# A change to a kernel

A Trainium2 kernel in Tile. Each change is traced through the code before it is run; then its result is given, and at the end why.

## The inputs

From the reference program:

~~~python
D_MODEL = 1024
BATCH = 1
SEQ = 256
DEPTH = 1
CHUNK = 64
MEM_LEN = 256
Q_BLOCK = 128
EPS = 1e-6
RET_HEADS = 4
RET_DK = D_MODEL // RET_HEADS
RET_DV = 2 * RET_DK
RET_THETA_BASE = 10000.0
DIFF_HEADS = 8
DIFF_DK = D_MODEL // (2 * DIFF_HEADS)
DIFF_DV = 2 * DIFF_DK
ROPE_THETA = 500000.0
ROT_DIM = DIFF_DK // 4
LAMBDA_INIT_SCALE = 0.1
MEM_HEADS = 4
MEM_DH = D_MODEL // MEM_HEADS
D_FF = 2816
N_BRANCHES = 3
RET_QK_W = RET_HEADS * RET_DK
RET_V_W = RET_HEADS * RET_DV
DIFF_QK_W = DIFF_HEADS * 2 * DIFF_DK
DIFF_V_W = DIFF_HEADS * DIFF_DV
MEM_Q_W = MEM_HEADS * MEM_DH
GATE_W = N_BRANCHES * D_MODEL
IN_SPLITS = (RET_QK_W, RET_QK_W, RET_V_W, RET_V_W, DIFF_QK_W, DIFF_QK_W, DIFF_V_W, MEM_Q_W, GATE_W)
D_IN = int(sum(IN_SPLITS))
IN_OFFSETS = tuple(int(o) for o in np.cumsum(IN_SPLITS)[:-1])
kernel_name = "hybrid_retention_diffattn_memory_macaron"
~~~

The reference program's inputs, by name, type and shape:

~~~text
x: float32 [1, 256, 1024]
mem: float32 [1, 256, 1024]
positions: int32 [1, 256]
ffn1_norm: float32 [1, 1024]
ffn1_w_gate: float32 [1, 1024, 2816]
ffn1_w_up: float32 [1, 1024, 2816]
ffn1_w_down: float32 [1, 2816, 1024]
mix_norm: float32 [1, 1024]
w_in: float32 [1, 1024, 13312]
b_gate: float32 [1, 3072]
ret_w_o: float32 [1, 2048, 1024]
diff_q_norm: float32 [1, 64]
diff_k_norm: float32 [1, 64]
diff_lambda_q1: float32 [1, 64]
diff_lambda_k1: float32 [1, 64]
diff_lambda_q2: float32 [1, 64]
diff_lambda_k2: float32 [1, 64]
diff_subln: float32 [1, 128]
diff_w_o: float32 [1, 1024, 1024]
mem_norm: float32 [1, 1024]
mem_w_kv: float32 [1, 1024, 2048]
mem_q_norm: float32 [1, 256]
mem_k_norm: float32 [1, 256]
mem_w_o: float32 [1, 1024, 1024]
w_out: float32 [1, 1024, 1024]
ffn2_norm: float32 [1, 1024]
ffn2_w_gate: float32 [1, 1024, 2816]
ffn2_w_up: float32 [1, 1024, 2816]
ffn2_w_down: float32 [1, 2816, 1024]
final_norm: float32 [1, 1024]
~~~

## The kernel

This version passes the check below.

~~~python
import math
from contextlib import ExitStack, nullcontext
import numpy as np
import concourse.bass as bass
import concourse.tile as tile
from concourse import mybir
from concourse.masks import make_identity
from concourse._compat import with_exitstack
F32 = mybir.dt.float32
F32R = mybir.dt.float32r
I32 = mybir.dt.int32
AF = mybir.ActivationFunctionType
ALU = mybir.AluOpType
AX = mybir.AxisListType.X
PSUM = bass.MemoryType.PSUM
P = 128
D = 1024
S = 256
NT = S // P
KT = D // P
FF = 2816
NPAIR = FF // 256
EPS = 1e-6
RH, RDK, RDV = 4, 256, 512
DH, DDK, DDV = 8, 64, 128
MH, MDH = 4, 256
ROT = 16
CHUNK = 64
LAM_INIT = 0.8 - 0.6 * math.exp(-0.0)
O_RQ, O_RK, O_RV, O_RG = 0, 1024, 2048, 4096
O_DQ, O_DK, O_DV, O_MQ, O_G = 6144, 7168, 8192, 9216, 10240
NEG = -1e30
LEAD = S + 1 + 512
WARM = 10
MAGIC = 12582912.0
TWO_PI = 2.0 * math.pi
def _pieces():
    out, rest = [], TWO_PI
    for step in (2.0 ** -8, 2.0 ** -19, 2.0 ** -30):
        c = math.floor(rest / step) * step
        out.append(c)
        rest -= c
    out.append(rest)
    return out
C1, C2, C3, C4 = _pieces()
@with_exitstack
def layer_kernel(ctx, tc, a):
    nc = tc.nc
    V, A, G, T = nc.vector, nc.scalar, nc.gpsimd, nc.tensor
    keep = tc.keep_in_program_order
    cp = ctx.enter_context(tc.tile_pool(name="cp", bufs=1))
    gp = ctx.enter_context(tc.tile_pool(name="gp", bufs=12))
    wp = ctx.enter_context(tc.tile_pool(name="wp", bufs=3))
    tp = ctx.enter_context(tc.tile_pool(name="tp", bufs=14))
    sp = ctx.enter_context(tc.tile_pool(name="sp", bufs=24))
    pp = ctx.enter_context(tc.tile_pool(name="pp", bufs=4, space=PSUM))
    cnt = [0]
    def nm(s):
        cnt[0] += 1
        return f"{s}_{cnt[0]}"
    def big(shape, dt=F32, n="g"):
        return gp.tile([P] + shape, dt, tag="g", name=nm(n))
    def mid(shape, dt=F32, n="t"):
        return tp.tile([P] + shape, dt, tag="t", name=nm(n))
    def small(n, nme="s"):
        return sp.tile([P, n], F32, tag="s", name=nm(nme))
    def const(shape, n, dt=F32):
        return cp.tile([P] + shape, dt, tag=n, name=n)
    def psj(shape):
        return pp.tile([P] + shape, F32, tag="pj", name=nm("pj"))
    def psa(shape):
        return pp.tile([P] + shape, F32, tag="at", name=nm("at"))
    lanes = []
    def tick():
        for lane in list(lanes):
            if next(lane, None) is None:
                lanes.remove(lane)
    def start(*gens):
        def chain():
            for g in gens:
                for _ in g:
                    yield 1
        lanes.append(chain())
    def finish():
        while lanes:
            tick()
    def wchunk(w, k0, kt, n0, n, deint=False, parts=1):
        shape = [kt, n]
        raw = wp.tile([P] + shape, F32, tag="raw", name=nm("raw"))
        hi = wp.tile([P] + shape, F32R, tag="hi", name=nm("hi"))
        lo = wp.tile([P] + shape, F32R, tag="lo", name=nm("lo"))
        src = w[k0 * P:(k0 + kt) * P, n0:n0 + n].rearrange("(k p) n -> p k n", p=P)
        step = kt // parts
        for q in range(parts):
            c = slice(q * step, (q + 1) * step)
            nc.sync.dma_start(raw[:, c, :], src[:, c, :])
        for q in range(parts):
            c = slice(q * step, (q + 1) * step)
            rv, hv, lv = raw[:, c, :], hi[:, c, :], lo[:, c, :]
            hb = hv.bitcast(F32)
            if deint:
                rv = rv.rearrange("p k (i e) -> p k e i", e=2)
                hv, lv, hb = (v.rearrange("p k (e i) -> p k e i", e=2) for v in (hv, lv, hb))
            A.copy(hv, rv)
            h = step // 2
            for e in (slice(0, h), slice(h, step)):
                V.tensor_sub(lv[:, e], rv[:, e], hb[:, e])
        return hi, lo
    class Pair:
        def __init__(self, n):
            self.t = [big([KT // 2, 2, S], F32R, n) for _ in range(2)]
        def both(self, k):
            return self.t[k // 4][:, k % 4, :, :]
        def part(self, i, k0, k1):
            return self.t[k0 // 4][:, k0 % 4:(k1 - 1) % 4 + 1, i, :]
        def hi(self, k0, k1):
            return self.part(0, k0, k1)
        def lo(self, k0, k1):
            return self.part(1, k0, k1)
        def h(self, k):
            return self.t[k // 4][:, k % 4, 0, :]
        def l(self, k):
            return self.t[k // 4][:, k % 4, 1, :]
    def mm_s(ps, w, xT, ks=(0, KT), first=True, last=True, turns=True):
        hi, lo = w
        k0, k1 = ks
        def upper(nt):
            for k in range(k0, k1):
                T.matmul(ps[nt], hi[:, k, nt * P:(nt + 1) * P], xT.both(k), start=(first and k == k0), stop=False,
                         skip_group_check=True)
        def lower(nt):
            for k in range(k0, k1):
                T.matmul(ps[nt][:, 0, :], lo[:, k, nt * P:(nt + 1) * P], xT.h(k), start=False,
                         stop=(last and k == k1 - 1), skip_group_check=True)
        for f, nt in ((upper, 0), (lower, 0), (upper, 1), (lower, 1)) if turns else (
                (upper, 0), (upper, 1), (lower, 0), (lower, 1)):
            f(nt)
    def joined(ps):
        o = mid([2, S], F32, "jo")
        for nt in range(2):
            A.copy(o[:, nt, :], ps[nt][:, 1, :])
            V.tensor_add(o[:, nt, :], ps[nt][:, 0, :], o[:, nt, :])
        return o
    def mm_b(ps, w, xT, t, k0, kt, first, last, c0=0, n=512):
        hi, lo = w
        tk = slice(t * P, (t + 1) * P)
        c = slice(c0, c0 + n)
        for k in range(kt):
            T.matmul(ps, xT.h(k0 + k)[:, tk], hi[:, k, c], start=(first and k == 0), stop=False)
            T.matmul(ps, xT.l(k0 + k)[:, tk], hi[:, k, c], start=False, stop=False)
        for k in range(kt):
            T.matmul(ps, xT.h(k0 + k)[:, tk], lo[:, k, c], start=False, stop=(last and k == kt - 1))
    def mm3(o, terms):
        n = 3 * len(terms)
        i = 0
        for ah, al, bh, bl in terms:
            for l, r in ((ah, bh), (ah, bl), (al, bh)):
                T.matmul(o, l, r, start=(i == 0), stop=(i == n - 1))
                i += 1
    def proj_b(w, n0, xT):
        ps = [psj([512]) for _ in range(NT)]
        for half in range(2):
            wc = wchunk(w, half * 4, 4, n0, 512)
            for t in range(NT):
                mm_b(ps[t], wc, xT, t, half * 4, 4, half == 0, half == 1)
            if half == 0:
                tick()
        return ps
    def proj_s(w, n0, xT, deint=False, alloc=None):
        ps = [(alloc or psj)([2, S]) for _ in range(2)]
        wc = wchunk(w, 0, KT, n0, 256, deint)
        mm_s(ps, wc, xT, turns=alloc is not None)
        return joined(ps)
    st = {}
    expo = const([8], "expo")
    def pow_rstd(ms, n, out=None):
        r = small(n, "rstd") if out is None else out
        G.tensor_tensor(r, ms, expo[:, :n], ALU.pow)
        return r
    def rstd_of(ss, n, count, out=None):
        ms = small(n, "ms")
        V.tensor_scalar(ms, ss, 1.0 / count, EPS, ALU.mult, ALU.add)
        return pow_rstd(ms, n, out)
    def rows_to_free(r, alloc):
        dg = mid([NT, P], F32, "dg")
        ps = alloc([S])
        for t in range(NT):
            st["dg"] = V.tensor_scalar_mul(dg[:, t, :], ident, r[:, t:t + 1]).ins
            keep(T.matmul(ps[:, t * P:(t + 1) * P], ones, dg[:, t, :], start=True, stop=True))
        rb = mid([S], F32, "rb")
        V.tensor_copy(rb, ps)
        return rb
    def split_gain(src, col, hi, lo):
        i = A.activation(hi, src, AF.Copy, scale=col)
        return i, V.scalar_tensor_tensor(lo, src, col, hi.bitcast(F32), ALU.mult, ALU.subtract)
    NCOL = a["cols"].shape[1]
    vcol = const([NCOL], "vcol")
    A.preload_act_table(AF.Silu)
    G_MQ, G_MK, G_SUB, G_DQ, G_MIX, G_MEM, G_F2 = 0, 2, 4, 5, 7, 15, 23
    def col(i):
        return vcol[:, i:i + 1]
    ident = const([P], "ident")
    ones = const([P], "ones")
    def transpose(out, in_):
        T.transpose(out, in_, ident)
    lead = [big([2, LEAD], F32, "lead") for _ in range(KT // 2)]
    lsrc = a["lead"].rearrange("p (k c) -> p k c", c=LEAD)
    cut = S + 1 + 256
    nc.sync.dma_start(lead[0][:, 0, 0:cut], lsrc[:, 0, 0:cut])
    nc.sync.dma_start(lead[0].rearrange("p k c -> p (k c)")[:, cut:], a["lead"][:, cut:2 * LEAD])
    for k in (2, 3):
        nc.sync.dma_start(lead[1][:, k - 2, :], lsrc[:, k, :])
    for q in (2, 3):
        nc.sync.dma_start(lead[q], lsrc[:, 2 * q:2 * q + 2, :])
    V.memset(ones, 1.0)
    V.memset(expo, -0.5)
    warm = psa([P])
    for i in range(WARM):
        T.matmul(warm, ones, ones, start=True, stop=True)
    make_identity(nc, ident)
    def split_rows(xr, g0):
        p = Pair("xp")
        for k in range(KT):
            split_gain(xr[:, k, :], col(g0 + k), p.h(k), p.l(k))
        return p
    class Hidden:
        def __init__(self, hi, lo):
            self.hi, self.lo = hi, lo
        def h(self, k):
            return self.hi[:, k, :]
        def l(self, k):
            return self.lo[:, k, :]
    def ffn(xT, w, rb, hooks, first, alloc, end=None):
        wg, wu, wd = w
        acc = []
        state = {}
        def hidden(sg, av):
            rv = state["rb"].unsqueeze(1).broadcast_to([P, 2, S])
            V.tensor_mul(sg, sg, rv)
            A.activation(sg, sg, AF.Silu)
            V.tensor_mul(av, av, sg)
            ah = mid([2, S], F32R, "ah")
            al = mid([2, S], F32R, "al")
            A.copy(ah, av)
            V.tensor_sub(al, av, ah.bitcast(F32))
            return Hidden(ah, al)
        def gate_up(j, alloc=None):
            return proj_s(wg, j * 256, xT, alloc=alloc), proj_s(wu, j * 256, xT, alloc=alloc)
        raw = [first, gate_up(1, alloc)]
        state["rb"] = rb()
        ready = [hidden(*p) for p in raw]
        for j in range(NPAIR):
            aT = ready.pop(0)
            if j in hooks:
                hooks[j]()
            if j == 0:
                with tc.issue_after(st["dg"]):
                    ready.append(hidden(*gate_up(j + 2)))
            elif j + 2 < NPAIR:
                ready.append(hidden(*gate_up(j + 2)))
            wc = wchunk(wd, 2 * j, 2, 0, D)
            if j == 0:
                acc = [[psa([512]) for _ in range(2)] for _ in range(NT)]
            if end and j == NPAIR - 2:
                held = wc, aT
                continue
            if end and j == NPAIR - 1:
                for t, c0, n in end:
                    ps = acc[t][c0 // 512][:, 0:n] if c0 % 512 == 0 else psj([n])
                    fresh = c0 % 512 != 0
                    mm_b(ps, *held, t, 0, 2, fresh, False, c0, n)
                    mm_b(ps, wc, aT, t, 0, 2, False, True, c0, n)
                acc.append(ps)
                continue
            for t in range(NT):
                for hf in range(2):
                    mm_b(acc[t][hf], wc, aT, t, 0, 2, j == 0, j == NPAIR - 1, hf * 512)
        return acc
    def resid(x, acc, t, hf, scale=0.5):
        c = slice(hf * 512, (hf + 1) * 512)
        return V.scalar_tensor_tensor(x[:, t, c], acc[t][hf], scale, x[:, t, c], ALU.mult, ALU.add)
    rows = const([288], "rows")
    gqk = const([2], "gqk")
    nlam = const([1], "nlam")
    cosT = const([2, S], "cosT")
    sinT = const([2, S], "sinT")
    dtab = const([NT, 2, 2, ROT], "dtab")
    rinv = const([1], "rinv")
    dinv = const([8], "dinv")
    dgain = rows[:, 0:32].rearrange("p (i d) -> p i d", d=ROT)
    lamr = rows[:, 32:288].rearrange("p (i d) -> p i d", d=DDK)
    def vcols():
        keep(G.dma_start(vcol, a["cols"]))
        keep(V.tensor_scalar_mul(col(G_SUB), col(G_SUB), 1.0 - LAM_INIT))
        keep(V.memset(vcol[0:ROT, G_DQ:G_DQ + 2], 1.0))
        keep(V.memset(vcol[64:64 + ROT, G_DQ:G_DQ + 2], 1.0))
        keep(V.tensor_mul(gqk, vcol[:, G_MQ:G_MQ + 2], vcol[:, G_MK:G_MK + 2]))
    def sincos(ang, n, cos_out, sin_out):
        n0 = mid([n], F32, "n0")
        n1 = mid([n], F32, "n1")
        n2 = mid([n], F32, "n2")
        def turns():
            V.tensor_scalar(n0, ang, 1.0 / TWO_PI, MAGIC, ALU.mult, ALU.add)
            V.tensor_scalar_sub(n0, n0, MAGIC)
        def take(*terms):
            for m, c in terms:
                V.scalar_tensor_tensor(ang, m, -c, ang, ALU.mult, ALU.add)
        turns()
        V.tensor_scalar_add(n2, n0, MAGIC * 2.0 ** 20)
        V.tensor_scalar_sub(n2, n2, MAGIC * 2.0 ** 20)
        V.tensor_sub(n0, n0, n2)
        V.tensor_scalar_add(n1, n0, MAGIC * 2.0 ** 12)
        V.tensor_scalar_sub(n1, n1, MAGIC * 2.0 ** 12)
        take((n2, C1), (n2, C2), (n1, C1), (n1, C2), (n2, C3))
        turns()
        take((n0, C1), (n0, C2), (n1, C3), (n2, C4), (n0, C3), (n1, C4), (n0, C4))
        turns()
        take((n0, C1), (n0, C2), (n0, C3 + C4))
        lim = 3.1415925
        V.tensor_scalar(ang, ang, lim, -lim, ALU.min, ALU.max)
        A.activation(sin_out, ang, AF.Sin)
        V.tensor_scalar_mul(n0, ang, -1.0)
        V.tensor_max(ang, ang, n0)
        V.tensor_scalar(ang, ang, -1.0, math.pi / 2, ALU.mult, ALU.add)
        A.activation(cos_out, ang, AF.Sin)
    def tables_ret():
        pi = mid([S], I32, "pi")
        keep(G.dma_start(pi, a["positions"].partition_broadcast(P)))
        keep(G.dma_start(rinv, a["c_rinv"]))
        keep(G.dma_start(dinv, a["c_dinv"].partition_broadcast(P)))
        keep(G.dma_start(rows[:, 0:288], a["rows"].partition_broadcast(P)))
        ang = mid([S], F32, "ang")
        V.tensor_copy(ang, pi)
        V.tensor_scalar_mul(ang, ang, rinv)
        sincos(ang, S, cosT[:, 0, :], sinT[:, 0, :])
        V.tensor_copy(cosT[:, 1, :], cosT[:, 0, :])
        V.tensor_scalar_mul(sinT[:, 1, :], sinT[:, 0, :], -1.0)
    def tables_diff():
        pc = small(2, "pc")
        pci = const([2], "pci", I32)
        keep(G.dma_start(pci, a["positions"].rearrange("(t p) -> p t", p=P)))
        V.tensor_copy(pc, pci)
        ang2 = small(16, "ang2")
        for t in range(NT):
            V.tensor_scalar_mul(ang2[:, t * 8:(t + 1) * 8], dinv, pc[:, t:t + 1])
        cs = small(16, "cs")
        sn = small(16, "sn")
        sincos(ang2, 16, cs, sn)
        for t in range(NT):
            for i in range(2):
                c8 = cs[:, t * 8:(t + 1) * 8]
                s8 = sn[:, t * 8:(t + 1) * 8]
                V.tensor_mul(dtab[:, t, i, 0, 0:8], c8, dgain[:, i, 0:8])
                V.tensor_mul(dtab[:, t, i, 0, 8:16], c8, dgain[:, i, 8:16])
                V.scalar_tensor_tensor(dtab[:, t, i, 1, 0:8], s8, -1.0, dgain[:, i, 8:16], ALU.mult, ALU.mult)
                V.tensor_mul(dtab[:, t, i, 1, 8:16], s8, dgain[:, i, 0:8])
    def lam():
        pr = mid([2, DDK], F32, "pr")
        V.tensor_mul(pr, lamr[:, 0:4:2, :], lamr[:, 1:4:2, :])
        sm = small(2, "sm")
        V.reduce_sum(sm, pr, axis=AX)
        A.activation(sm, sm, AF.Exp)
        V.tensor_sub(nlam, sm[:, 1:2], sm[:, 0:1])
        V.tensor_scalar_add(nlam, nlam, -LAM_INIT)
    x = big([NT, D], F32, "x")
    def first_ffn1():
        pg, pu = ([psa([2, S]) for _ in range(2)] for _ in range(2))
        xT = Pair("xp")
        w = [[wp.tile([P, KT // 2, 512], F32R, tag=n, name=nm(n)) for n in ("hi", "lo")] for _ in range(2)]
        def split_w(k, c):
            hi, lo = (v[:, k % 4, c] for v in w[k // 4])
            raw = lead[k // 2][:, k % 2, S + 1:][:, c]
            keep(A.copy(hi, raw))
            keep(V.tensor_sub(lo, raw, hi.bitcast(F32)))
        def mm(ps, k, c0):
            hi, lo = (v[:, k % 4, c0:c0 + 256] for v in w[k // 4])
            for nt in range(2):
                T.matmul(ps[nt], hi[:, nt * P:(nt + 1) * P], xT.both(k), start=(k == 0), stop=False,
                         skip_group_check=True)
            for nt in range(2):
                T.matmul(ps[nt][:, 0, :], lo[:, nt * P:(nt + 1) * P], xT.h(k), start=False, stop=(k == KT - 1),
                         skip_group_check=True)
        for k in range(KT):
            blk = lead[k // 2][:, k % 2, :]
            for i in split_gain(blk[:, 0:S], blk[:, S:S + 1], xT.h(k), xT.l(k)):
                keep(i)
            for c in ((slice(0, 256), slice(256, 512)) if k == 0 else (slice(0, 512),)):
                split_w(k, c)
            mm(pg, k, 0)
            mm(pu, k, 256)
        st["xT"] = xT
        return joined(pg), joined(pu)
    def stats1():
        xv = a["x"].rearrange("(t p) d -> p t d", p=P)
        for t in range(NT):
            nc.sync.dma_start(x[:, t, :], xv[:, t, :])
        return token_rstd(psa, "half1")
    def token_rstd(alloc, name, behind=None):
        ss = small(NT, "ss")
        j = big([NT, D], F32, "sq")
        with tc.issue_after(behind) if behind else nullcontext():
            for t in range(NT):
                A.activation(j[:, t, :], x[:, t, :], AF.Square, accum_out=ss[:, t:t + 1])
        r = rstd_of(ss, NT, D)
        rb = rows_to_free(r, alloc)
        st[name] = const([NT], name)
        V.tensor_scalar_mul(st[name], r, 0.5)
        return rb
    def mem_load():
        mt = big([KT, S], F32, "memT")
        nc.sync.dma_start(mt, a["memT"].rearrange("(k p) t -> p k t", p=P))
        m = big([NT, D], F32, "mem")
        nc.sync.dma_start(m, a["mem"].rearrange("(t p) d -> p t d", p=P))
        st["mem"], st["mt"] = m, mt
    def mem_norm():
        m = st["mem"]
        ss = small(NT, "ss")
        for t in range(NT):
            A.activation(m[:, t, :], m[:, t, :], AF.Square, accum_out=ss[:, t:t + 1])
        memr = const([NT], "memr")
        rstd_of(ss, NT, D, out=memr)
        memr2 = const([NT], "memr2")
        V.tensor_mul(memr2, memr, memr)
        st["memr"], st["memr2"] = memr, memr2
        st["memT"] = split_rows(st["mt"], G_MEM)
    hooks = {1: vcols, 2: tables_ret, 3: tables_diff, 5: mem_load, 7: mem_norm}
    w1s = (a["ffn1_w_gate"], a["ffn1_w_up"], a["ffn1_w_down"])
    pgu = first_ffn1()
    acc = ffn(st["xT"], w1s, stats1, hooks, pgu, psj)
    hT = Pair("hp")
    def mix_norm():
        xs = big([NT, D], F32, "xs")
        for t in range(NT):
            for hf in range(2):
                resid(x, acc, t, hf, st["half1"][:, t:t + 1])
            ss = small(1, "ss")
            A.activation(xs[:, t, :], x[:, t, :], AF.Square, accum_out=ss)
            r = rstd_of(ss, 1, D)
            V.tensor_scalar_mul(xs[:, t, :], x[:, t, :], r)
        lam()
        yield 1
        yield 1
        for q in range(4):
            ps = psa([2, S])
            for k in range(2):
                for t in range(NT):
                    transpose(ps[:, k, t * P:(t + 1) * P], xs[:, t, (2 * q + k) * P:(2 * q + k + 1) * P])
            for k in range(2):
                kk = 2 * q + k
                split_gain(ps[:, k, :], col(G_MIX + kk), hT.h(kk), hT.l(kk))
            if q == 1:
                yield 1
    start(mix_norm())
    tick()
    memT = st["memT"]
    w_in = a["w_in"]
    w_kv = a["mem_w_kv"]
    def group_stats(ps, ss, n, width):
        for i in range(n):
            j = mid([width], F32, "junk")
            A.activation(j, ps[:, i * width:(i + 1) * width], AF.Square, accum_out=ss[:, i:i + 1])
    mk = big([NT, D], F32, "mk")
    mkh = big([MH, 2, S], F32R, "mkh")
    mkl = big([MH, 2, S], F32R, "mkl")
    def mem_kT():
        yield 1
        yield 1
        for h in range(MH):
            ps = psa([2, S])
            for d in range(2):
                for t in range(NT):
                    transpose(ps[:, d, t * P:(t + 1) * P], mk[:, t, h * MDH + d * P:h * MDH + (d + 1) * P])
            for d in range(2):
                split_gain(ps[:, d, :], gqk[:, d:d + 1], mkh[:, h, d, :], mkl[:, h, d, :])
            yield 1
    for b in range(2):
        ps = proj_b(w_kv, b * 512, memT)
        for t in range(NT):
            ss = small(2, "ss")
            group_stats(ps[t], ss, 2, MDH)
            V.tensor_scalar_mul(ss, ss, st["memr2"][:, t:t + 1])
            r = rstd_of(ss, 2, MDH)
            V.tensor_scalar_mul(r, r, st["memr"][:, t:t + 1])
            for i in range(2):
                c = slice(b * 512 + i * MDH, b * 512 + (i + 1) * MDH)
                V.tensor_scalar_mul(mk[:, t, c], ps[t][:, i * MDH:(i + 1) * MDH], r[:, i:i + 1])
        tick()
    start(mem_kT())
    mvh = big([NT, D], F32R, "mvh")
    mvl = big([NT, D], F32R, "mvl")
    for b in range(2):
        ps = proj_b(w_kv, D + b * 512, memT)
        for t in range(NT):
            c = slice(b * 512, (b + 1) * 512)
            split_gain(ps[t], st["memr"][:, t:t + 1], mvh[:, t, c], mvl[:, t, c])
        tick()
    def diff_nat(off, which):
        nat = big([NT, D], F32, "dn")
        for b in range(2):
            ps = proj_b(w_in, off + b * 512, hT)
            for t in range(NT):
                sq = mid([512], F32, "sq")
                A.activation(sq, ps[t], AF.Square)
                ss = small(8, "ss")
                V.reduce_sum(ss, sq.rearrange("p (g d) -> p g d", d=DDK), axis=AX)
                r = rstd_of(ss, 8, DDK)
                V.tensor_mul(
                    nat[:, t, b * 512:(b + 1) * 512].rearrange("p (g d) -> p g d", d=DDK),
                    ps[t].rearrange("p (g d) -> p g d", d=DDK),
                    r.unsqueeze(2).broadcast_to([P, 8, DDK]),
                )
            tick()
        return nat
    def diff_T(nat, which, oT):
        for t in range(NT):
            v = nat[:, t, :].rearrange("p (g d) -> p g d", d=DDK)
            t1 = mid([16, ROT], F32, "r1")
            t2 = mid([16, ROT], F32, "r2")
            ca = dtab[:, t, which, 0, :].unsqueeze(1).broadcast_to([P, 16, ROT])
            sa = dtab[:, t, which, 1, 0:8].unsqueeze(1).broadcast_to([P, 16, 8])
            sb = dtab[:, t, which, 1, 8:16].unsqueeze(1).broadcast_to([P, 16, 8])
            V.tensor_mul(t1, v[:, :, 0:ROT], ca)
            V.tensor_mul(t2[:, :, 0:8], v[:, :, 8:16], sa)
            V.tensor_mul(t2[:, :, 8:16], v[:, :, 0:8], sb)
            V.tensor_add(v[:, :, 0:ROT], t1, t2)
        yield 1
        yield 1
        for h2 in range(DH // 2):
            ps = psa([2, S])
            for i in range(2):
                for t in range(NT):
                    transpose(ps[:, i, t * P:(t + 1) * P], nat[:, t, (2 * h2 + i) * P:(2 * h2 + i + 1) * P])
            V.tensor_scalar_mul(oT[:, 2 * h2:2 * h2 + 2, :], ps, col(G_DQ + which))
            if h2 == 1:
                yield 1
    dqn = diff_nat(O_DQ, 0)
    dqT = big([DH, S], F32, "dqT")
    start(diff_T(dqn, 0, dqT))
    dkn = diff_nat(O_DK, 1)
    dkT = big([DH, S], F32, "dkT")
    start(diff_T(dkn, 1, dkT))
    mqn = {}
    mss = const([NT * MH], "mss")
    mrq = const([NT * MH], "mrq")
    for b in range(2):
        ps = proj_b(w_in, O_MQ + b * 512, hT)
        for t in range(NT):
            group_stats(ps[t], mss[:, t * MH + 2 * b:t * MH + 2 * b + 2], 2, MDH)
            mqn[b, t] = mid([512], F32, "mq")
            V.tensor_copy(mqn[b, t], ps[t])
        tick()
    mo = Pair("mo")
    def mem_head(h):
        ps = psa([2, S])
        for d in range(2):
            for t in range(NT):
                c = (h % 2) * MDH + d * P
                transpose(ps[:, d, t * P:(t + 1) * P], mqn[h // 2, t][:, c:c + P])
        qh = mid([2, S], F32R, "qh")
        ql = mid([2, S], F32R, "ql")
        A.copy(qh, ps)
        V.tensor_sub(ql, ps, qh.bitcast(F32))
        yield 1
        ps = psa([NT, S])
        for t in range(NT):
            c = slice(t * P, (t + 1) * P)
            mm3(ps[:, t, :], [(qh[:, d, c], ql[:, d, c], mkh[:, h, d, :], mkl[:, h, d, :]) for d in range(2)])
        mx = small(2, "mx")
        V.reduce_max(mx, ps, axis=AX)
        nb = small(2, "nb")
        sums = small(2, "sums")
        e = mid([NT, S], F32, "e")
        for t in range(NT):
            sc = mrq[:, t * MH + h:t * MH + h + 1]
            V.scalar_tensor_tensor(nb[:, t:t + 1], mx[:, t:t + 1], -1.0, sc, ALU.mult, ALU.mult)
            A.activation(e[:, t, :], ps[:, t, :], AF.Exp, bias=nb[:, t:t + 1], scale=sc,
                         accum_out=sums[:, t:t + 1])
        rs = small(2, "rs")
        V.reciprocal(rs, sums)
        for t in range(NT):
            V.tensor_scalar_mul(e[:, t, :], e[:, t, :], rs[:, t:t + 1])
        yield 1
        pt = psa([2, S])
        for m in range(2):
            for t in range(NT):
                transpose(pt[:, m, t * P:(t + 1) * P], e[:, t, m * P:(m + 1) * P])
        eh = mid([2, S], F32R, "eh")
        el = mid([2, S], F32R, "el")
        A.copy(eh, pt)
        V.tensor_sub(el, pt, eh.bitcast(F32))
        yield 1
        po = psa([2, S])
        for d in range(2):
            c = slice(h * MDH + d * P, h * MDH + (d + 1) * P)
            mm3(po[:, d, :], [(mvh[:, m, c], mvl[:, m, c], eh[:, m, :], el[:, m, :]) for m in range(2)])
        hs = mo.hi(2 * h, 2 * h + 2)
        A.copy(hs, po)
        V.tensor_sub(mo.lo(2 * h, 2 * h + 2), po, hs.bitcast(F32))
    rstd_of(mss, NT * MH, MDH, out=mrq)
    V.tensor_scalar_mul(mrq, mrq, 1.0 / math.sqrt(MDH))
    def wait(n):
        for _ in range(n):
            yield 1
    for h in range(MH):
        start(wait(h), mem_head(h))
    dv = big([NT, D], F32, "dv")
    for b in range(2):
        ps = proj_b(w_in, O_DV + b * 512, hT)
        for t in range(NT):
            A.copy(dv[:, t, b * 512:(b + 1) * 512], ps[t])
        tick()
    do = Pair("do")
    def diff_pair(hp):
        heads = (2 * hp, 2 * hp + 1)
        sums = small(8, "sums")
        es = []
        for i, h in enumerate(heads):
            e = []
            s = [psa([3, P]) for _ in range(2)]
            def score(r, t):
                pr = slice(r * 64, (r + 1) * 64)
                keep(T.matmul(s[r][:, t:2 * t + 1, :], dqT[pr, h, t * P:(t + 1) * P], dkT[pr, h, 0:(t + 1) * P],
                              start=True, stop=True))
            score(1, 0)
            with tc.high_priority():
                score(0, 0)
                score(1, 1)
                score(0, 1)
            mx = small(6, "mx")
            for r in range(2):
                V.memset(s[r][0:64, 0:3:2, 64:128], NEG)
                V.reduce_max(mx[:, 3 * r:3 * r + 3], s[r], axis=AX)
            V.tensor_max(mx[:, 1:6:3], mx[:, 1:6:3], mx[:, 2:6:3])
            V.tensor_scalar_mul(mx, mx, -0.125)
            for r in range(2):
                w = mid([3, P], F32, "e")
                A.activation(w[:, 0, :], s[r][:, 0, :], AF.Exp, bias=mx[:, 3 * r:3 * r + 1], scale=0.125,
                             accum_out=sums[:, 2 * i + r:2 * i + r + 1])
                A.activation(w[:, 1:3, :], s[r][:, 1:3, :], AF.Exp, bias=mx[:, 3 * r + 1:3 * r + 2], scale=0.125,
                             accum_out=sums[:, 4 + 2 * i + r:5 + 2 * i + r])
                e.append(w)
            es.append(e)
            yield 1
        rs = small(8, "rs")
        V.reciprocal(rs, sums)
        cf = small(4, "cf")
        V.tensor_mul(cf, rs[:, 1:8:2], sums[:, 0:8:2])
        V.tensor_scalar_mul(cf, cf, nlam)
        for i in range(2):
            e, w = es[i]
            V.scalar_tensor_tensor(e[:, 0, :], w[:, 0, :], cf[:, i:i + 1], e[:, 0, :], ALU.mult, ALU.add)
            V.scalar_tensor_tensor(e[:, 1:3, :], w[:, 1:3, :], cf[:, 2 + i:3 + i], e[:, 1:3, :],
                                   ALU.mult, ALU.add)
        yield 1
        yield 1
        aT = []
        for i in range(2):
            e = es[i][0]
            pt = psa([3, P])
            for c in range(3):
                transpose(pt[:, c, :], e[:, c, :])
            at = mid([3, P], F32, "aT")
            A.copy(at, pt)
            aT.append(at)
        yield 1
        po = psa([2, 2, P])
        for i, h in enumerate(heads):
            c = slice(h * DDV, (h + 1) * DDV)
            T.matmul(po[:, 0, i, :], aT[i][:, 0, :], dv[:, 0, c], start=True, stop=True)
            T.matmul(po[:, 1, i, :], aT[i][:, 1, :], dv[:, 0, c], start=True, stop=False)
            T.matmul(po[:, 1, i, :], aT[i][:, 2, :], dv[:, 1, c], start=False, stop=True)
        pf = po.rearrange("p t i d -> p (t i) d")
        sq = mid([4, P], F32, "sq")
        A.activation(sq, pf, AF.Square)
        ss = small(4, "ss")
        V.reduce_sum(ss, sq, axis=AX)
        r0 = rs[:, 0:8:2]
        V.tensor_mul(ss, ss, r0)
        V.tensor_mul(ss, ss, r0)
        r = rstd_of(ss, 4, DDV)
        V.tensor_mul(r, r, r0)
        dn = mid([4, P], F32, "dn")
        V.tensor_mul(dn, pf, r.unsqueeze(2).broadcast_to([P, 4, P]))
        yield 1
        yield 1
        pt = psa([2, S])
        for i in range(2):
            for t in range(NT):
                transpose(pt[:, i, t * P:(t + 1) * P], dn[:, t * 2 + i, :])
        split_gain(pt, col(G_SUB), do.hi(2 * hp, 2 * hp + 2), do.lo(2 * hp, 2 * hp + 2))
    def gates(b):
        g = big([NT, D], F32, "tg")
        for n in range(2):
            c = slice(n * 512, (n + 1) * 512)
            bias = mid([512], F32, "bg")
            G.dma_start(bias, a["b_gate"][b * D + n * 512:b * D + (n + 1) * 512].partition_broadcast(P))
            ps = proj_b(w_in, O_G + b * D + n * 512, hT)
            for t in range(NT):
                V.tensor_add(g[:, t, c], ps[t], bias)
                A.activation(g[:, t, c], g[:, t, c], AF.Tanh, scale=0.5)
            tick()
        return g
    def merge(g, n, ps, m):
        c = slice(n * 512, (n + 1) * 512)
        for t in range(NT):
            gs = g[:, t, c]
            V.scalar_tensor_tensor(gs, gs, 1.0, ps[t], ALU.add, ALU.mult)
            if m is not None:
                V.tensor_add(m[:, t, c], m[:, t, c], gs)
    def branch(g, w, oT, m):
        for n in range(2):
            merge(g, n, proj_b(w, n * 512, oT), m)
            tick()
    start(wait(0), diff_pair(0), diff_pair(2))
    start(wait(5), diff_pair(1), diff_pair(3))
    m = gates(2)
    branch(m, a["mem_w_o"], mo, None)
    ro = [Pair("ro") for _ in range(2)]
    def ret_rope(o):
        t2 = mid([2, S], F32, "rt")
        V.tensor_mul(t2, o, sinT)
        V.tensor_mul(o, o, cosT)
        V.tensor_add(o[:, 0, :], o[:, 0, :], t2[:, 1, :])
        V.tensor_add(o[:, 1, :], o[:, 1, :], t2[:, 0, :])
        return o
    def ret_proj(h):
        dm = mid([3, P], F32, "dm")
        nc.sync.dma_start(dm, a["c_decay"][h].rearrange("p (c q) -> p c q", q=P))
        qT = ret_rope(proj_s(w_in, O_RQ + h * RDK, hT, True))
        tick()
        kT = ret_rope(proj_s(w_in, O_RK + h * RDK, hT, True))
        tick()
        pv = proj_b(w_in, O_RV + h * RDV, hT)
        rv = big([2, NT, RDV], F32R, "rv")
        for t in range(NT):
            A.copy(rv[:, 0, t, :], pv[t])
            V.tensor_sub(rv[:, 1, t, :], pv[t], rv[:, 0, t, :].bitcast(F32))
        tick()
        pg = proj_b(w_in, O_RG + h * RDV, hT)
        sg = []
        for t in range(NT):
            s = mid([RDV], F32, "sg")
            A.activation(s, pg[t], AF.Tanh, scale=0.5)
            V.scalar_tensor_tensor(s, s, 1.0, pg[t], ALU.add, ALU.mult)
            sg.append(s)
        tick()
        start(ret_attn(h, qT, kT, rv, sg, dm))
    def ret_attn(h, qT, kT, rv, sg, dm):
        ps = psa([3, P])
        pf = ps.rearrange("p c q -> p (c q)")
        for e in range(2):
            T.matmul(pf[:, 0:S], kT[:, e, 0:P], qT[:, e, :], start=(e == 0), stop=(e == 1))
        for e in range(2):
            T.matmul(ps[:, 2, :], kT[:, e, P:2 * P], qT[:, e, P:2 * P], start=(e == 0), stop=(e == 1))
        V.tensor_mul(dm, ps, dm)
        sh = mid([3, P], F32R, "sh")
        sl = mid([3, P], F32R, "sl")
        A.copy(sh, dm)
        V.tensor_sub(sl, dm, sh.bitcast(F32))
        yield 1
        ss = small(2, "ss")
        yield 1
        po = []
        for t in range(NT):
            p = psa([RDV])
            terms = ((0, 0),) if t == 0 else ((1, 0), (2, 1))
            mm3(p, [(sh[:, c, :], sl[:, c, :], rv[:, 0, k, :], rv[:, 1, k, :]) for c, k in terms])
            j = mid([RDV], F32, "junk")
            A.activation(j, p, AF.Square, accum_out=ss[:, t:t + 1])
            po.append(p)
        r = rstd_of(ss, 2, RDV)
        V.tensor_scalar_mul(r, r, 0.5)
        for t in range(NT):
            V.scalar_tensor_tensor(sg[t], po[t], r[:, t:t + 1], sg[t], ALU.mult, ALU.mult)
        yield 1
        yield 1
        o = ro[h // 2]
        f0 = (h % 2) * 4
        for t in range(NT):
            pt = psa([4, P])
            for f in range(4):
                transpose(pt[:, f, :], sg[t][:, f * P:(f + 1) * P])
            tk = slice(t * P, (t + 1) * P)
            hs = o.hi(f0, f0 + 4)[:, :, tk]
            A.copy(hs, pt)
            V.tensor_sub(o.lo(f0, f0 + 4)[:, :, tk], pt, hs.bitcast(F32))
    ret_proj(0)
    ret_proj(1)
    t1 = gates(1)
    branch(t1, a["diff_w_o"], do, m)
    ret_proj(2)
    ret_proj(3)
    t0 = gates(0)
    finish()
    mp = Pair("mp")
    def merged_T(n):
        for q in (2 * n, 2 * n + 1):
            ps = psj([2, S])
            for k in range(2):
                for t in range(NT):
                    transpose(ps[:, k, t * P:(t + 1) * P], m[:, t, (2 * q + k) * P:(2 * q + k + 1) * P])
            hs = mp.hi(2 * q, 2 * q + 2)
            A.copy(hs, ps)
            V.tensor_sub(mp.lo(2 * q, 2 * q + 2), ps, hs.bitcast(F32))
    for n in range(2):
        ps = [psj([512]) for _ in range(NT)]
        for q in range(4):
            wc = wchunk(a["ret_w_o"], q * 4, 4, n * 512, 512)
            for t in range(NT):
                mm_b(ps[t], wc, ro[q // 2], t, (q % 2) * 4, 4, q == 0, q == 3)
            if n == 1 and q == 1:
                merged_T(0)
        merge(t0, n, ps, m)
    acc = [[psa([512]) for _ in range(2)] for _ in range(NT)]
    xT = Pair("fp")
    def out_T(q):
        ps = psa([2, S])
        for k in range(2):
            for t in range(NT):
                transpose(ps[:, k, t * P:(t + 1) * P], x[:, t, (2 * q + k) * P:(2 * q + k + 1) * P])
        for k in range(2):
            kk = 2 * q + k
            st["fp"] = split_gain(ps[:, k, :], col(G_F2 + kk), xT.h(kk), xT.l(kk))[0].ins
    for half in range(2):
        for hf in range(2):
            wc = wchunk(a["w_out"], half * 4, 4, hf * 512, 512)
            for t in range(NT):
                mm_b(acc[t][hf], wc, mp, t, half * 4, 4, half == 0, half == 1)
                if half == 1 and hf == 1 and t == 0:
                    out_T(0)
                    out_T(1)
            if half == 0 and hf == 0:
                merged_T(1)
            if half == 1:
                for t in range(NT):
                    resid(x, acc, t, hf)
    def first_ffn2():
        pg, pu = ([psj([2, S]) for _ in range(2)] for _ in range(2))
        w0 = wchunk(a["ffn2_w_gate"], 0, KT, 0, 256, parts=2)
        w1 = wchunk(a["ffn2_w_up"], 0, KT, 0, 256, parts=2)
        mm_s(pg, w0, xT, (0, 4), last=False)
        mm_s(pu, w1, xT, (0, 4), last=False)
        out_T(2)
        out_T(3)
        mm_s(pg, w0, xT, (4, 8), first=False)
        jg = joined(pg)
        mm_s(pu, w1, xT, (4, 8), first=False)
        return jg, joined(pu)
    pgu = first_ffn2()
    gfin = big([D], F32, "gfin")
    G.dma_start(gfin, a["final_norm"].partition_broadcast(P))
    w2s = (a["ffn2_w_gate"], a["ffn2_w_up"], a["ffn2_w_down"])
    end = ((0, 0, 512), (0, 512, 512), (1, 0, 512), (1, 512, 256), (1, 768, 256))
    acc = ffn(xT, w2s, lambda: token_rstd(psj, "half2", st["fp"]), {}, pgu, psa, end)
    ov = a["out"].rearrange("(t p) d -> p t d", p=P)
    o = big([NT, D], F32, "o")
    def scaled(t, c0, c1, r):
        if t == 0 or c1 <= 512:
            keep(A.activation(o[:, t, c0:c1], o[:, t, c0:c1], AF.Copy, scale=r))
        else:
            keep(V.scalar_tensor_tensor(o[:, t, c0:c1], x[:, t, c0:c1], r, gfin[:, c0:c1], ALU.mult, ALU.mult))
    def added(ps, t, c0, c1):
        keep(V.scalar_tensor_tensor(x[:, t, c0:c1], ps, st["half2"][:, t:t + 1], x[:, t, c0:c1], ALU.mult, ALU.add))
    def squared(t, c0, c1, ss):
        keep(A.activation(mid([c1 - c0], F32, "junk"), x[:, t, c0:c1], AF.Square, accum_out=ss))
    def mean(ms, ss, fresh):
        if fresh:
            keep(V.tensor_scalar(ms, ss, 1.0 / D, EPS, ALU.mult, ALU.add))
        else:
            keep(V.scalar_tensor_tensor(ms, ss, 1.0 / D, ms, ALU.mult, ALU.add))
    def gained(t, c0, c1):
        keep(V.tensor_mul(o[:, t, c0:c1], x[:, t, c0:c1], gfin[:, c0:c1]))
    def block_first():
        ss, ms = small(2, "ss"), small(1, "ms")
        for hf in range(2):
            c0, c1 = hf * 512, hf * 512 + 512
            added(acc[0][hf], 0, c0, c1)
            squared(0, c0, c1, ss[:, hf:hf + 1])
            gained(0, c0, c1)
            mean(ms, ss[:, hf:hf + 1], hf == 0)
        r = pow_rstd(ms, 1)
        for c0, c1 in ((0, 512), (512, D)):
            scaled(0, c0, c1, r)
            nc.sync.dma_start(ov[:, 0, c0:c1], o[:, 0, c0:c1])
    def block_last():
        ss, ms = small(3, "ss"), small(1, "ms")
        added(acc[1][0], 1, 0, 512)
        squared(1, 0, 512, ss[:, 0:1])
        gained(1, 0, 512)
        added(acc[1][1], 1, 512, D)
        squared(1, 512, 768, ss[:, 1:2])
        mean(ms, ss[:, 0:1], True)
        added(acc[2], 1, 768, D)
        keep(V.scalar_tensor_tensor(mid([256], F32, "junk"), x[:, 1, 768:D], 1.0, x[:, 1, 768:D], ALU.mult, ALU.mult,
                                    accum_out=ss[:, 2:3]))
        mean(ms, ss[:, 1:2], False)
        mean(ms, ss[:, 2:3], False)
        r = pow_rstd(ms, 1)
        cuts = ((256, 512), (512, 768), (0, 256), (768, D))
        for c0, c1 in cuts:
            scaled(1, c0, c1, r)
        for eng, c0, c1 in ((nc.sync, 256, 768), (nc.scalar, 0, 256), (nc.sync, 768, D)):
            eng.dma_start(ov[:, 1, c0:c1], o[:, 1, c0:c1])
    block_first()
    block_last()
def _constants():
    f = np.float32
    lin = np.arange(RDK // 2, dtype=f) * (f(1) / f(RDK // 2 - 1))
    rinv = f(1) / np.power(10000.0, lin.astype(np.float64)).astype(f)
    dinv = f(1) / np.power(500000.0, np.arange(0, ROT, 2) / ROT).astype(f)
    i = np.arange(S)
    dec = np.zeros((RH, P, 3 * P), f)
    for h in range(RH):
        lg = np.float64(np.log(1.0 - 2.0 ** (-5.0 - h)).astype(f))
        full = np.exp(lg * np.abs(i[:, None] - i[None, :]))
        full = full * ((i[:, None] // CHUNK) <= (i[None, :] // CHUNK)) * RDK ** -0.5
        dec[h, :, 0:S] = full[0:P, :]
        dec[h, :, S:] = full[P:, P:]
    return {
        "c_rinv": rinv.reshape(P, 1).astype(f),
        "c_dinv": dinv.astype(f),
        "c_decay": dec,
    }
def _arrays(inputs):
    v = {n: np.ascontiguousarray(x)[0] for n, x in inputs.items()}
    def cols(n):
        return v[n].reshape(-1, P).T
    def twice(n):
        return np.concatenate([v[n], v[n]]).reshape(P, 1)
    out = {n: v[n] for n in v if v[n].ndim == 2}
    out["positions"] = v["positions"]
    out["final_norm"] = v["final_norm"]
    out["b_gate"] = v["b_gate"]
    lead = np.concatenate(
        [v["x"].T, v["ffn1_norm"].reshape(D, 1), v["ffn1_w_gate"][:, 0:256], v["ffn1_w_up"][:, 0:256]], axis=1)
    out["lead"] = lead.reshape(KT, P, LEAD).transpose(1, 0, 2).reshape(P, KT * LEAD)
    out["memT"] = v["mem"].T
    out["cols"] = np.concatenate(
        [cols("mem_q_norm"), cols("mem_k_norm"), cols("diff_subln"), twice("diff_q_norm"),
         twice("diff_k_norm"), cols("mix_norm"), cols("mem_norm"), cols("ffn2_norm")], axis=1)
    out["rows"] = np.concatenate(
        [v["diff_q_norm"][:ROT], v["diff_k_norm"][:ROT], v["diff_lambda_q1"], v["diff_lambda_k1"],
         v["diff_lambda_q2"], v["diff_lambda_k2"]])
    out.update(_constants())
    return {n: np.ascontiguousarray(x) for n, x in out.items()}
def kernel(**inputs):
    import concourse.bacc as bacc
    from concourse.bass_utils import run_bass_kernel_spmd
    nc = bacc.Bacc("TRN2", target_bir_lowering=False, num_devices=1)
    arrays, args = {}, {}
    for name, v in _arrays(inputs).items():
        arrays[f"in_{name}"] = v
        args[name] = nc.dram_tensor(f"in_{name}", v.shape, mybir.dt.from_np(v.dtype), kind="ExternalInput").ap()
    args["out"] = nc.dram_tensor("out_0", (S, D), F32, kind="ExternalOutput").ap()
    with tile.TileContext(nc) as tc:
        layer_kernel(tc, args)
    r = run_bass_kernel_spmd(nc, [arrays], core_ids=[0])
    return r.results[0]["out_0"].reshape(1, S, D)
~~~

## The check

Each version is built for the chip and then run in the instruction-level simulator with its race detector on. The run must end, and the outputs must be finite and agree with the reference within bounds. A version can fail by a data race, a semaphore race, a deadlock, NaN or inf, wrong values, a read of memory that it has not written, or a refusal by the build. The simulator fills memory that was never written with NaN and refuses most reads of bytes that still belong to an earlier tile. Tile gives a tile its slot at its first write; tiles of one tag take their slots in the order in which the code first writes them, while other ready work may be reordered; a deadlock over slots is found when the kernel is built.

## Change 1, to the kernel above

~~~diff
--- before.py
+++ after.py
@@ -614,33 +614,43 @@
         heads = (2 * hp, 2 * hp + 1)
         sums = small(8, "sums")
         es = []
-        for i, h in enumerate(heads):
+        bank = [psa([4, P]) for _ in range(3)]
+        at0 = {(0, 1): (0, 0), (1, 1): (0, 1), (0, 0): (1, 0), (1, 0): (1, 1)}
+        at1 = {(0, 1): (0, 2), (0, 0): (2, 0), (1, 0): (1, 2), (1, 1): (2, 2)}
+        def score(i, r, t):
+            pr, h = slice(r * 64, (r + 1) * 64), heads[i]
+            b, c = (at0, at1)[t][i, r]
+            keep(T.matmul(bank[b][:, c:c + t + 1, :], dqT[pr, h, t * P:(t + 1) * P], dkT[pr, h, 0:(t + 1) * P],
+                          start=True, stop=True, skip_group_check=True))
+        order = [(0, 0, 1), (0, 1, 1), (0, 0, 0), (0, 1, 0), (1, 0, 0), (1, 1, 0), (1, 0, 1), (1, 1, 1)]
+        score(*order[0])
+        with tc.high_priority():
+            for c in order[1:]:
+                score(*c)
+        mx = small(12, "mx")
+        for b in range(3):
+            s = bank[b]
+            if b < 2:
+                V.memset(s[0:64, 0:2, 64:128], NEG)
+                V.memset(s[0:64, 3, 64:128], NEG)
+            else:
+                V.memset(s[0:64, 1:4:2, 64:128], NEG)
+            V.reduce_max(mx[:, 4 * b:4 * b + 4], s, axis=AX)
+        V.tensor_max(mx[:, 2:8:4], mx[:, 2:8:4], mx[:, 3:8:4])
+        V.tensor_max(mx[:, 8:12:2], mx[:, 8:12:2], mx[:, 9:12:2])
+        V.tensor_scalar_mul(mx, mx, -0.125)
+        for i in range(2):
             e = []
-            s = [psa([3, P]) for _ in range(2)]
-            def score(r, t):
-                pr = slice(r * 64, (r + 1) * 64)
-                keep(T.matmul(s[r][:, t:2 * t + 1, :], dqT[pr, h, t * P:(t + 1) * P], dkT[pr, h, 0:(t + 1) * P],
-                              start=True, stop=True))
-            score(1, 0)
-            with tc.high_priority():
-                score(0, 0)
-                score(1, 1)
-                score(0, 1)
-            mx = small(6, "mx")
-            for r in range(2):
-                V.memset(s[r][0:64, 0:3:2, 64:128], NEG)
-                V.reduce_max(mx[:, 3 * r:3 * r + 3], s[r], axis=AX)
-            V.tensor_max(mx[:, 1:6:3], mx[:, 1:6:3], mx[:, 2:6:3])
-            V.tensor_scalar_mul(mx, mx, -0.125)
             for r in range(2):
                 w = mid([3, P], F32, "e")
-                A.activation(w[:, 0, :], s[r][:, 0, :], AF.Exp, bias=mx[:, 3 * r:3 * r + 1], scale=0.125,
-                             accum_out=sums[:, 2 * i + r:2 * i + r + 1])
-                A.activation(w[:, 1:3, :], s[r][:, 1:3, :], AF.Exp, bias=mx[:, 3 * r + 1:3 * r + 2], scale=0.125,
-                             accum_out=sums[:, 4 + 2 * i + r:5 + 2 * i + r])
+                for (b, c), d0, d1, k in ((at0[i, r], 0, 1, 0), (at1[i, r], 1, 3, 4)):
+                    j = 4 * b + c
+                    A.activation(w[:, d0:d1, :], bank[b][:, c:c + d1 - d0, :], AF.Exp, bias=mx[:, j:j + 1], scale=0.125,
+                                 accum_out=sums[:, k + 2 * i + r:k + 2 * i + r + 1])
                 e.append(w)
             es.append(e)
-            yield 1
+        yield 1
+        yield 1
         rs = small(8, "rs")
         V.reciprocal(rs, sums)
         cf = small(4, "cf")
~~~

### Trace

1. Hunk, in order.
 - Two `psa([3, P])` tiles per head become three `psa([4, P])` tiles per pair, `bank[0..2]`, tag "at", 4 slots, 2 KiB (one bank) each.
 - `at0` and `at1` map (head, r) to (bank, column block) for t=0 and t=1.
 - `score(i, r, t)` gains `skip_group_check=True`. `order` lists eight matmuls; the first is at normal priority and seven are under `tc.high_priority()`.
 - `mx` grows from 6 to 12 columns. Masks, maxima and exponentials are re-indexed.
 - The `yield 1` inside the head loop becomes two yields after it.

2. Where does each score land?
 - (0,0,1): bank 2 blocks 0:2. (0,1,1): bank 0 blocks 2:4. (0,0,0): bank 1 block 0. (0,1,0): bank 0 block 0.
 - (1,0,0): bank 1 block 1. (1,1,0): bank 0 block 1. (1,0,1): bank 1 blocks 2:4. (1,1,1): bank 2 blocks 2:4.
 - That is 4+4+4 blocks, each written once, with no overlap. Every byte that `reduce_max(..., s)` reads is written. The largest write is 256 fp32 columns within one bank.

3. Does `start=True` in a shared bank destroy a neighbour? The Trainium skill's PSUM page says the first-matmul flag clears written-bits over the bank but leaves the data. Each score is a group of its own (`start=True, stop=True`) and nothing accumulates later, so the cleared bits cost no value.

4. Are the masks right? Only diagonal blocks need queries 0:64 masked against keys 64:128.
 - Banks 0 and 1: blocks 0 and 1 are t=0 diagonals, block 2 is keys 0:128 of t=1, block 3 is the t=1 diagonal. `0:2` and `3` are masked.
 - Bank 2: blocks 1 and 3 are the t=1 diagonals. `1:4:2` gives exactly 1 and 3.
 - The memsets are fp32 on VectorE, which may write PSUM at that width.

5. Maxima. `mx[:, 4b:4b+4]` receives four values per bank.
 - `2:8:4` is {2,6}, paired with `3:8:4` = {3,7}. `8:12:2` is {8,10}, paired with {9,11}.
 - Readers use j=4b+c. For t=0 these are (0,1)→0, (1,1)→1, (0,0)→4, (1,0)→5. For t=1 they are (0,1)→2, (0,0)→8, (1,0)→6, (1,1)→10.
 - Each j holds the right row maximum, scaled by -0.125 beforehand.

6. Exponentials. For k=0, `w[:, 0:1, :]` reads one block; for k=4, `w[:, 1:3, :]` reads two, `c:c+2`. The sums columns are 2i+r and 4+2i+r, covering 0..7 once. The later `rs[:, 1:8:2]` with `sums[:, 0:8:2]` still pairs r=1 with r=0 of the same head. Bias and accumulator are [P,1].

7. Can the "at" slots deadlock? First writes come in the order bank 2, bank 0, bank 1. All three are read by the last activation, before the yield. No other lane carries an "at" tile across a yield: `mem_head`, `diff_T` and `ret_attn` read theirs within the step. Once the first feed-forward's four are read, before the pairs start, `acc` takes four again only after `finish()`. Three of four slots are needed, and earlier tiles' readers do not depend on these scores.

8. Can the "t" slots (14) deadlock, given four `w` tiles now live one tick earlier? Ticks are counted from the mem heads' start; the dv loop uses 4.
 - Tick 5, pair 0 starts: head 2 holds `eh`, `el`; head 3 holds `e`; the gate bias is one. 4+4 = 8.
 - Tick 12, pair 2 starts after pair 0's last step: pair 1 holds 4, so 8 in all. Pair 1 then combines to 2, and the following `dm`, `jo`, `rt` give about 9.
 - Tick 17, pair 3 starts: `dm`, qT, kT, one `dn`, plus 4 = 8. The two `sg` tiles bring 10.
 All are below 14.

9. Do the lanes still finish on time? The yield count per pair is unchanged (two, then two, one, two). Pair 3 ends at tick 24, and `branch(t1, a["diff_w_o"], do, m)` begins after tick 28. `do` is fully written first.

10. Do different row tiles share a bank? r=0 reads partitions 0:64 and r=1 reads 64:128, so these are two row tiles. Bank 0 is all r=1 and bank 1 all r=0. Bank 2 is mixed: (0,0,1) from row tile 0 and (1,1,1) from row tile 64, on all partitions. The previous code kept `s[r]` separate. The skill's PSUM page warns that simultaneous writes from different row tiles into one bank and quadrant collide, and queue order alone does not cover that case. No semaphore lies between the two.

11. Can the two really be in flight together? `keep(...)` fixes the sequence: (0,0,1) is first and (1,1,1) eighth. Between them row tile 0 is used by (0,0,0), (1,0,0) and (1,0,1). Each needs the same array rows, with new weights, and so streams after (0,0,1). The skill's TensorE page states that matmuls start and end monotonically in program order. So (1,1,1) starts no earlier than (1,0,1), which follows two complete row-tile-0 matmuls after (0,0,1). Overlap in bank 2 would need (0,0,1) to outlast them. Adjacent pairs such as (0,0,1)/(0,1,1) and (1,0,1)/(1,1,1) always use different banks. By that timing the writes are disjoint; whether the race detector credits this chain is not settled by the printed lines.

12. Other engines on these banks: the memsets, maxima and exponentials follow the matmuls by tile dependencies, and same-bank accesses of two engines within a tile are serialised. The next user of a slot waits for its release.

13. Weighing. Values, masks, indices, slots and lane timing all close. The riskiest access is (1,1,1) into bank 2 after (0,0,1) from the other row tile. What closes it is `order`, which puts them first and last with three row-tile-0 matmuls between, together with in-order matmul start and completion. A pass is forecast, with a bank conflict reported as a race as the main alternative.

Verdict before the run: it passes the check (chance of passing: 60 in 100).

### Result

The version failed with a data race.

~~~text
PsumBankConflict: PSUM bank conflict (core 0): PE WRITE(at_490_3091) and the earlier PE WRITE(at_490_3091) both use PSUM bank 2, partitions 0-31, and nothing orders them: the earlier instruction is PE instruction #1745 and engine PE is only synchronized with PE instructions through #1732. PSUM collision: two Tensor Engine matmuls from different row tiles (stationary operands at SBUF partitions 0 and 64, tiling mode 64x128) write the same PSUM bank quadrant (partitions 0-127 and 0-127) without ordering. The PE array runs different row tiles of one tiling mode concurrently; on trn2 this is NRT error 1004 (PSUM_COLLISION) at 4 or more fp32 columns per matmul and silently wrong sums at 1-2 columns.
Prior Instruction I-3092 :  PE Matmult out=[dt.float32@at_490_3091_set:[[512, 128], [1, 256]]] in=[dt.float32@dkT_374_2523_set:[[2048, 64], [1, 256]], dt.float32@dqT_332_2321_set+128:[[2048, 64], [1, 128]]] start_tensor_calc=True stop_tensor_calc=True tile_size=(64, 128) tile_position=(0, 0) 
Current Instruction I-3099 :  PE Matmult out=[dt.float32@at_490_3091_set+256:[[512, 128], [1, 256]]] in=[dt.float32@dkT_374_2523_set+131328:[[2048, 64], [1, 256]], dt.float32@dqT_332_2321_set+131456:[[2048, 64], [1, 128]]] start_tensor_calc=True stop_tensor_calc=True tile_size=(64, 128) tile_position=(64, 0)  update:S[PE_49]++1
~~~

## Trying a fix

Step 10 found this fault. at_490_3091 is `bank[2]`; I-3092 is (0,0,1) at row 0, I-3099 (PE #1745) is (1,1,1) at row 64, offset 256. PE is synchronized only through #1732, so step 11's queue order supplies no semaphore; another engine's access between them can.

~~~diff
--- before.py
+++ after.py
@@ -626,4 +626,5 @@
         score(*order[0])
         with tc.high_priority():
+            V.memset(bank[2][0:64, 1:4:2, 64:128], NEG)
             for c in order[1:]:
                 score(*c)
~~~

The added memset overlaps (0,0,1) in block 1 and (1,1,1) in block 3, so VectorE waits for the first matmul and TensorE waits for VectorE. The last matmul overwrites block 3, and the later memset masks it again. Three banks, their slots and the maxima stay as they are. Banks 0 and 1 each hold one row tile. Remaining risk is a slot or scheduling fault that the race hid; a pass is likely. Chance of passing: 86 in 100.

The patched version passed the check.

The run confirms that the early memset on `bank[2]` puts a VectorE wait between its two row tiles; the patched version was not run on a chip. It cures the fault and keeps three banks, but the last score now waits for VectorE. Row-tile-pure tiles through `at1` would need all four "at" slots. The try's "I-3099 (PE #1745)" is false: in the message #1745 is the earlier instruction, I-3092.

## Why change 1 failed

The rule is in the message and in the Trainium skill's PSUM page: different row tiles may not access one bank at the same time, and software must synchronize them. Disjoint columns do not help. Before the change, `s[r]` gave every bank a single row tile.

Whether a chip would collide here is unclear. Three row-tile-0 matmuls lie between the pair.

The trace in hindsight. Step 10 reached the exact pair and stated that "No semaphore lies between the two". Step 11 then argued it away: "By that timing the writes are disjoint". It took in-order start and completion, plus three intervening row-tile-0 matmuls, for ordering. The Trainium skill's TensorE page reports monotone start and end from traces, and the same page shows matmuls of different row tiles starting about 4 ns apart and overlapping. Monotone completion therefore does not separate two row tiles.

`keep(...)` fixes issue order and adds no completion wait. Step 11 left the checker's view "not settled", and step 13 still called the access closed, against the rule that step 10 had cited. The patched version supplies the missing wait through another engine and leaves `order`, `at0` and `at1` as they were.

The placement, mask, maximum and sum indices of steps 2 and 4 to 6 hold. The trace named no second fault, and the run of the patched version showed none.

To carry over. When matmuls that start at different SBUF partitions are repacked into shared PSUM tiles, list the row tile of every writer of each bank. Two row tiles of one tiling mode in one bank and quadrant with only queue order between them is a conflict to this checker, here even with six matmuls between the two.
